# Layer hand-over from the layer-0 PLE phase into the layer-1 first feed-forward: slab splits and normalised-input preparation moved, plus removal of unused names

A Trainium2 kernel in raw Bass, reviewed for correctness before it was run.

## The reference

~~~python
import math
import jax, jax.numpy as jnp
from jax import lax
import numpy as np
D_MODEL = 1024
BATCH = 1
SEQ = 512
DEPTH = 2
DEC_BATCH = 8
DEC_SEQ = 1
PAST_LEN = 512
PAGE_SIZE = 128
N_MIXERS = 2
N_HEADS = 16
HEAD_DIM = D_MODEL // N_HEADS
D_FF = 2816
CONV_WIDTH = 31
D_PLE = 256
Q_BLOCK = 128
RMS_EPS = 1e-6
LN_EPS = 1e-5
LOGIT_BIAS_INIT = -7.0
N_ATTN_LAYERS = (DEPTH + 1) // 2
N_CONV_LAYERS = DEPTH // 2
kernel_name = "stickbreaking_conformer_macaron_step"
def rmsnorm(x, g):
    xf = x.astype(jnp.float32)
    y = xf * lax.rsqrt(jnp.mean(xf * xf, axis=-1, keepdims=True) + RMS_EPS) * g.astype(jnp.float32)
    return y.astype(x.dtype)
def layernorm(x, g, b):
    xf = x.astype(jnp.float32)
    mu = jnp.mean(xf, axis=-1, keepdims=True)
    var = jnp.mean(jnp.square(xf - mu), axis=-1, keepdims=True)
    y = (xf - mu) * lax.rsqrt(var + LN_EPS) * g.astype(jnp.float32) + b.astype(jnp.float32)
    return y.astype(x.dtype)
def swiglu(h, wg, wu, wd):
    return (jax.nn.silu(h @ wg) * (h @ wu)) @ wd
def qkv_project(h, w_qkv, q_gain, k_gain):
    B, T, _ = h.shape
    qkv = (h @ w_qkv).reshape(B, T, 3, N_HEADS, HEAD_DIM)
    q = rmsnorm(qkv[:, :, 0], q_gain)
    k = rmsnorm(qkv[:, :, 1], k_gain)
    return q, k, qkv[:, :, 2]
def sb_attend(q, k, v, bias, q_pos, k_pos):
    scale = 1.0 / math.sqrt(q.shape[-1])
    z = jnp.einsum('bqhd,bkhd->bhqk', q, k).astype(jnp.float32) * scale \
        + bias.astype(jnp.float32)[None, :, None, None]
    mask = k_pos[None, :] < q_pos[:, None]
    log_not = jnp.where(mask, jax.nn.log_sigmoid(-z), 0.0)
    after = lax.cumsum(log_not, axis=3, reverse=True) - log_not
    a = jnp.where(mask, jnp.exp(jax.nn.log_sigmoid(z) + after), 0.0)
    return jnp.einsum('bhqk,bkhd->bqhd', a.astype(v.dtype), v)
def sb_prompt(q, k, v, bias):
    B, T, H, Dh = q.shape
    nb = T // Q_BLOCK
    qb = q.reshape(B, nb, Q_BLOCK, H, Dh).transpose(1, 0, 2, 3, 4)
    pos = jnp.arange(T, dtype=jnp.int32)
    posb = pos.reshape(nb, Q_BLOCK)
    ob = lax.map(lambda a: sb_attend(a[0], k, v, bias, a[1], pos), (qb, posb))
    return ob.transpose(1, 0, 2, 3, 4).reshape(B, T, H, Dh)
def conv_module(h, buf, w_in, w_dw, b_dw, ln_g, ln_b, w_out):
    u = h @ w_in
    g = u[..., :D_MODEL] * jax.nn.sigmoid(u[..., D_MODEL:])
    xc = jnp.concatenate([buf.astype(g.dtype), g], axis=1)
    y = lax.conv_general_dilated(xc, w_dw[:, None, :].astype(xc.dtype), window_strides=(1,),
                                 padding='VALID', dimension_numbers=('NWC', 'WIO', 'NWC'),
                                 feature_group_count=D_MODEL) + b_dw
    y = jax.nn.silu(layernorm(y, ln_g, ln_b))
    return y @ w_out, xc[:, -(CONV_WIDTH - 1):]
def setup_inputs(seed: int = 0) -> dict:
    key = jax.random.key(seed)
    ks = iter(jax.random.split(key, 48))
    f32 = jnp.float32
    def nrm(shape, scale):
        return jax.random.normal(next(ks), shape, f32) * scale
    def gain(shape):
        return 1.0 + 0.05 * jax.random.normal(next(ks), shape, f32)
    n_pages = PAST_LEN // PAGE_SIZE
    n_used = DEC_BATCH * n_pages
    n_phys = n_used + max(1, n_used // 4)
    page_table = jax.random.permutation(next(ks), n_phys)[:n_used].reshape(DEC_BATCH, n_pages).astype(jnp.int32)
    return {
        "x_prompt": nrm((BATCH, SEQ, D_MODEL), 1.0),
        "x_sample": nrm((DEC_BATCH, DEC_SEQ, D_MODEL), 1.0),
        "cache_k": nrm((N_ATTN_LAYERS, n_phys, PAGE_SIZE, N_HEADS, HEAD_DIM), 1.0),
        "cache_v": nrm((N_ATTN_LAYERS, n_phys, PAGE_SIZE, N_HEADS, HEAD_DIM), 1.0),
        "state_conv": nrm((N_CONV_LAYERS, DEC_BATCH, CONV_WIDTH - 1, D_MODEL), 0.5),
        "page_table": page_table,
        "p_prompt": nrm((DEPTH, BATCH, SEQ, D_PLE), 1.0),
        "p_sample": nrm((DEPTH, DEC_BATCH, DEC_SEQ, D_PLE), 1.0),
        "norm_ffn1": gain((DEPTH, D_MODEL)),
        "ffn1_wg": nrm((DEPTH, D_MODEL, D_FF), D_MODEL ** -0.5),
        "ffn1_wu": nrm((DEPTH, D_MODEL, D_FF), D_MODEL ** -0.5),
        "ffn1_wd": nrm((DEPTH, D_FF, D_MODEL), D_FF ** -0.5),
        "norm_mix": gain((DEPTH, D_MODEL)),
        "attn_w_qkv": nrm((N_ATTN_LAYERS, D_MODEL, 3 * D_MODEL), D_MODEL ** -0.5),
        "attn_q_norm": gain((N_ATTN_LAYERS, HEAD_DIM)),
        "attn_k_norm": gain((N_ATTN_LAYERS, HEAD_DIM)),
        "attn_logit_bias": LOGIT_BIAS_INIT + nrm((N_ATTN_LAYERS, N_HEADS), 0.1),
        "attn_w_o": nrm((N_ATTN_LAYERS, D_MODEL, D_MODEL), D_MODEL ** -0.5),
        "conv_w_in": nrm((N_CONV_LAYERS, D_MODEL, 2 * D_MODEL), D_MODEL ** -0.5),
        "conv_w_dw": nrm((N_CONV_LAYERS, CONV_WIDTH, D_MODEL), CONV_WIDTH ** -0.5),
        "conv_b_dw": nrm((N_CONV_LAYERS, D_MODEL), 0.02),
        "conv_ln_g": gain((N_CONV_LAYERS, D_MODEL)),
        "conv_ln_b": nrm((N_CONV_LAYERS, D_MODEL), 0.02),
        "conv_w_out": nrm((N_CONV_LAYERS, D_MODEL, D_MODEL), D_MODEL ** -0.5),
        "norm_ffn2": gain((DEPTH, D_MODEL)),
        "ffn2_wg": nrm((DEPTH, D_MODEL, D_FF), D_MODEL ** -0.5),
        "ffn2_wu": nrm((DEPTH, D_MODEL, D_FF), D_MODEL ** -0.5),
        "ffn2_wd": nrm((DEPTH, D_FF, D_MODEL), D_FF ** -0.5),
        "norm_ple": gain((DEPTH, D_MODEL)),
        "ple_w_gate": nrm((DEPTH, D_MODEL, D_MODEL), D_MODEL ** -0.5),
        "ple_w_proj": nrm((DEPTH, D_PLE, D_MODEL), D_PLE ** -0.5),
    }
def reference(x_prompt, x_sample, cache_k, cache_v, state_conv, page_table, p_prompt, p_sample,
              norm_ffn1, ffn1_wg, ffn1_wu, ffn1_wd, norm_mix,
              attn_w_qkv, attn_q_norm, attn_k_norm, attn_logit_bias, attn_w_o,
              conv_w_in, conv_w_dw, conv_b_dw, conv_ln_g, conv_ln_b, conv_w_out,
              norm_ffn2, ffn2_wg, ffn2_wu, ffn2_wd, norm_ple, ple_w_gate, ple_w_proj):
    xp, xs = x_prompt, x_sample
    Bp, Tp, _ = xp.shape
    Bs, Ts, _ = xs.shape
    kp_l, vp_l, ks_l, vs_l, cp_l, cs_l = [], [], [], [], [], []
    for i in range(DEPTH):
        xp = xp + 0.5 * swiglu(rmsnorm(xp, norm_ffn1[i]), ffn1_wg[i], ffn1_wu[i], ffn1_wd[i])
        xs = xs + 0.5 * swiglu(rmsnorm(xs, norm_ffn1[i]), ffn1_wg[i], ffn1_wu[i], ffn1_wd[i])
        hp = rmsnorm(xp, norm_mix[i])
        hs = rmsnorm(xs, norm_mix[i])
        j = i // N_MIXERS
        if i % N_MIXERS == 0:
            bias = attn_logit_bias[j]
            qp, kp, vp = qkv_project(hp, attn_w_qkv[j], attn_q_norm[j], attn_k_norm[j])
            op = sb_prompt(qp, kp, vp, bias)
            qs, ks_, vs = qkv_project(hs, attn_w_qkv[j], attn_q_norm[j], attn_k_norm[j])
            past_k = cache_k[j][page_table].reshape(Bs, -1, N_HEADS, HEAD_DIM).astype(ks_.dtype)
            past_v = cache_v[j][page_table].reshape(Bs, -1, N_HEADS, HEAD_DIM).astype(vs.dtype)
            past = past_k.shape[1]
            k_all = jnp.concatenate([past_k, ks_], axis=1)
            v_all = jnp.concatenate([past_v, vs], axis=1)
            q_pos = past + jnp.arange(Ts, dtype=jnp.int32)
            k_pos = jnp.arange(past + Ts, dtype=jnp.int32)
            os_ = sb_attend(qs, k_all, v_all, bias, q_pos, k_pos)
            xp = xp + op.reshape(Bp, Tp, D_MODEL) @ attn_w_o[j]
            xs = xs + os_.reshape(Bs, Ts, D_MODEL) @ attn_w_o[j]
            kp_l.append(kp); vp_l.append(vp); ks_l.append(ks_); vs_l.append(vs)
        else:
            zero_buf = jnp.zeros((Bp, CONV_WIDTH - 1, D_MODEL), hp.dtype)
            mp, bufp = conv_module(hp, zero_buf, conv_w_in[j], conv_w_dw[j], conv_b_dw[j],
                                   conv_ln_g[j], conv_ln_b[j], conv_w_out[j])
            ms, bufs = conv_module(hs, state_conv[j], conv_w_in[j], conv_w_dw[j], conv_b_dw[j],
                                   conv_ln_g[j], conv_ln_b[j], conv_w_out[j])
            xp = xp + mp
            xs = xs + ms
            cp_l.append(bufp); cs_l.append(bufs)
        xp = xp + 0.5 * swiglu(rmsnorm(xp, norm_ffn2[i]), ffn2_wg[i], ffn2_wu[i], ffn2_wd[i])
        xs = xs + 0.5 * swiglu(rmsnorm(xs, norm_ffn2[i]), ffn2_wg[i], ffn2_wu[i], ffn2_wd[i])
        xp = xp + jax.nn.sigmoid(rmsnorm(xp, norm_ple[i]) @ ple_w_gate[i]) * (p_prompt[i].astype(xp.dtype) @ ple_w_proj[i])
        xs = xs + jax.nn.sigmoid(rmsnorm(xs, norm_ple[i]) @ ple_w_gate[i]) * (p_sample[i].astype(xs.dtype) @ ple_w_proj[i])
    new_k_prompt = jnp.stack(kp_l)
    new_v_prompt = jnp.stack(vp_l)
    new_k_sample = jnp.stack(ks_l)
    new_v_sample = jnp.stack(vs_l)
    new_conv_prompt = jnp.stack(cp_l)
    new_conv_sample = jnp.stack(cs_l)
    return (xp, xs, new_k_prompt, new_v_prompt, new_k_sample, new_v_sample, new_conv_prompt, new_conv_sample)
_drawn_inputs = setup_inputs
def setup_inputs(seed=0):
    import zlib
    import numpy as np
    out = dict(_drawn_inputs(seed))
    spreads = {}
    factors = {'attn_q_norm': 64.0,
     'attn_logit_bias': 64.0,
     'conv_b_dw': 3.374,
     'conv_ln_b': 6.621,
     'norm_ple': 4.886,
     'cache_v': 8.0,
     'attn_w_o': 8.0}
    for name, (base, spread) in spreads.items():
        noise = np.random.default_rng([zlib.crc32(name.encode()), seed]).standard_normal(out[name].shape)
        drawn = base * np.exp(spread * noise) if base else spread * noise
        out[name] = __import__('jax').numpy.asarray(drawn.astype(out[name].dtype))
    for name, factor in factors.items():
        out[name] = (out[name] * factor).astype(out[name].dtype)
    return out
~~~

## The kernel before

This version passed the check below.

Parts that the change does not touch are left out, as marked.

~~~python
from contextlib import ExitStack
import concourse.bass as bass
from concourse import mybir
F32 = mybir.dt.float32
F32R = mybir.dt.float32r
I32 = mybir.dt.int32
ACT = mybir.ActivationFunctionType
ALU = mybir.AluOpType
AX = mybir.AxisListType
ds = bass.ds
P = 128
D = 1024
KD = D // P
FF = 2816
KF = FF // P
KH = KF // 2
TP = 512
NT = TP // P
NS = 8
T = TP + NS
HALF = T // 2
NH = 16
HD = 64
NP = KD
PG = 4
TAPS = 31
PAD = TAPS - 1
TAPS_DVE, TAPS_ACT, TAPS_PE = 16, 12, 3
LAST_DVE, LAST_ACT, LAST_PE = 13, 8, 10
RING = 4
DP = 256
KP = DP // P
EPS = 1e-6
LN_EPS = 1e-5
SLAB = KH * P
LOG_EXP = "natural_log_exp_and_others"
NORMS = ("norm_ffn1", "norm_mix", "norm_ffn2", "norm_ple")
VECS = 11 * KD
def build(nc, io):
    ctx = ExitStack()
    with ctx:
        def sb(name, shape, dt=F32):
            return ctx.enter_context(nc.sbuf_tensor(name, shape, dt))
        def sem(name):
            return ctx.enter_context(nc.semaphore(name))
# ... lines 46 to 72 left out
        def phase_memory(*specs):
            with ExitStack() as stack:
                return [stack.enter_context(nc.sbuf_tensor(n, s, d)) for n, s, d in specs]
# ... lines 76 to 84 left out
            ("a_b", [P, 2 * (TP + 6 * P)], F32), ("kc", [P, PG, D], F32), ("vc", [P, PG, D], F32),
            ("zs", [P, PG, 2 * NS], F32), ("ls", [P, PG, 2 * NS], F32),
            ("sps", [P, PG, 2 * NS], F32), ("runs", [P, PG, 2 * NS], F32))
        q_all, = phase_memory(("q_all", [P, KD, T], F32))
        g_pad, tap_now, tap_prods, tap_sum, tap_own, diag0, diag1, g_last, st_rows, st, y, c_hi, c_lo, cv_tok = phase_memory(
            ("g_pad", [P, 2, PAD + TP], F32), ("tap_now", [P, 2, TAPS], F32), ("tap_prods", [P, RING, TP], F32),
            ("tap_sum", [P, 2, TP], F32), ("tap_own", [P, 2, TP], F32), ("diag0", [P, TAPS_PE, P], F32),
            ("diag1", [P, LAST_PE, P], F32), ("g_last", [P, KD, PAD + NS], F32), ("st_rows", [4 * PAD, 2, D], F32),
            ("st", [P, KD, NS, PAD], F32), ("y", [P, KD, T], F32), ("c_hi", [P, KD, T], F32R),
            ("c_lo", [P, KD, T], F32R), ("cv_tok", [PAD + NS, D], F32))
        p_hi, p_lo, pp, out_tok, outs_tok = phase_memory(
            ("p_hi", [P, KP, T], F32R), ("p_lo", [P, KP, T], F32R), ("pp", [P, KD, T], F32),
            ("out_tok", [P, 2, NT, P], F32), ("outs_tok", [NS, D], F32))
        ps = ctx.enter_context(nc.psum_tensor("ps", [P, 4, 2, 512], F32))
        q_f = sumsq
        q_raw, k_raw, v_f, qk_r = s_gate, s_up, s_act, s_prod
        k_tok = log_ms[:, 0:TP].rearrange("p (n f) -> p n f", n=NT)
        kvs_tok = square[0:NS, 1, 0:2 * P].rearrange("p (c f) -> p c f", c=2)
        q_bc = run[:, :, :].rearrange("p e t -> p (e t)")
        q_diag = l_b[:, 1, :, :].rearrange("p e t -> p (e t)")
        def halves(ap):
            return ap.rearrange("p (b n) -> p b n", b=2)
        def slot(s):
            return ps[:, s, :, 0:HALF]
        def flat(s, b=0):
            return ps[:, s, b, :]
        slab_in = [sem("slab_in0"), sem("slab_in1")]
        slab_hi = sem("slab_hi")
        slab_lo = sem("slab_lo")
        slab_used = sem("slab_used")
        evac = sem("evac")
        h_hi_ok = sem("h_hi_ok")
        h_lo_ok = sem("h_lo_ok")
        sq_ok = sem("sq_ok")
        acc_ok = sem("acc_ok")
        stat_mm = sem("stat_mm")
        log_ok = sem("log_ok")
        rms_ok = sem("rms_ok")
        act_fn = sem("act_fn")
        prod_ok = sem("prod_ok")
        a_hi_ok = sem("a_hi_ok")
        a_lo_ok = sem("a_lo_ok")
        const_ok = sem("const_ok")
        const_set = sem("const_set")
        first_in = [sem(f"first_in{n}") for n in range(6)]
        load_t = sem("load_t")
        vec_t = sem("vec_t")
        vec_ok = sem("vec_ok")
        p_in = sem("p_in")
        p_t = sem("p_t")
        p_hi_ok = sem("p_hi_ok")
        p_lo_ok = sem("p_lo_ok")
        pp_mm = sem("pp_mm")
        pp_ok = sem("pp_ok")
        prod_x = sem("prod_x")
        x_new = sem("x_new")
        at = {}
        slab = tile = norm = hid = xt = fn = pr = 0
        for layer in range(2):
            for name in (("load",) if layer == 0 else ()) + ("up1", "down1", "mix", "mixout", "up2", "down2", "ple"):
                at[name, layer] = dict(slab=slab, tile=tile, norm=norm, hid=hid, xt=xt, fn=fn)
                if name == "load":
                    tile += KD
                    xt += KD
                if name[:2] == "up":
                    slab += 2 * KF
                    tile += 2 * KF
                    fn += KF
                    hid += KF
                    norm += 1
                if name[:4] == "down":
                    slab += 2 * KD
                    tile += KD
# ... lines 158 to 168 left out
                if name == "ple":
# ... lines 170 to 173 left out
                    norm += 1
        def gain_col(layer, which, m):
            return gains[:, ds((which * 2 + layer) * KD + m, 1)]
        def load_slab(sp, n, j, src, kt):
            sp.wait_ge(slab_lo, n - 1)
            dst = w_raw[:, j, 0:kt * P].rearrange("p (k c) -> p k c", k=kt)
            sp.dma_start(dst, src).then_inc(slab_in[j], 16)
        def split_hi(act, n, half, j, cols=KD * P):
            act.wait_ge(slab_in[j], 16 * half + 16)
            act.wait_ge(slab_used, n - 1)
            act.activation(w_hi[:, j, 0:cols], w_raw[:, j, 0:cols], ACT.Copy).then_inc(slab_hi, 1)
        def split_lo(dve, n, j, cols=KD * P):
            dve.wait_ge(slab_hi, n + 1)
            dve.tensor_tensor(w_lo[:, j, 0:cols], w_raw[:, j, 0:cols], w_hi[:, j, 0:cols].bitcast(F32),
                              ALU.subtract).then_inc(slab_lo, 1)
        def products(pe, out, j, w0, kts, hi, lo, k0, first, last, wait_k=None, token_halves=(0, 1)):
            for k in kts:
                if wait_k is not None:
                    wait_k(k)
                w = slice(w0 + k * P, w0 + (k + 1) * P)
# ... lines 194 to 199 left out
        def x_post_act(act, at_, layer, which, m, m2):
            xm = x[:, ds(m, 1), :].rearrange("p a t -> p (a t)")
            if at_["xt"] or m > 1:
                act.wait_ge(acc_ok, at_["xt"] + m - 1)
            act.wait_ge(evac, at_["tile"] + m + 1)
            act.activation(h_hi[:, ds(m, 1), :].rearrange("p a t -> p (a t)"), xm, ACT.Copy,
                           scale=gain_col(layer, which, m)).then_inc(h_hi_ok, 1)
            act.activation(square[:, m2, :], xm, ACT.Square).then_inc(sq_ok, 1)
        def x_post_dve(dve, at_, layer, which, m):
            dve.wait_ge(h_hi_ok, at_["xt"] + m + 1)
            dve.scalar_tensor_tensor(h_lo[:, ds(m, 1), :].rearrange("p a t -> p (a t)"),
                                     x[:, ds(m, 1), :].rearrange("p a t -> p (a t)"), gain_col(layer, which, m),
                                     h_hi[:, ds(m, 1), :].rearrange("p a t -> p (a t)").bitcast(F32),
                                     ALU.mult, ALU.subtract).then_inc(h_lo_ok, 1)
        def x_add_pool(pool, at_, m, m2, first=False):
            pool.wait_ge(sq_ok, at_["xt"] + m + 1)
            if first:
                if at_["norm"]:
                    pool.wait_ge(stat_mm, at_["norm"])
                pool.tensor_copy(sumsq[:, :], square[:, m2, :]).then_inc(acc_ok, 1)
            else:
                pool.wait_ge(acc_ok, at_["xt"] + m)
                pool.tensor_tensor(sumsq[:, :], sumsq[:, :], square[:, m2, :], ALU.add).then_inc(acc_ok, 1)
        def stat_pe(pe, a):
            pe.wait_ge(acc_ok, a["xt"])
            for b in range(2):
                ins = pe.matmul(ps[:, 3, b, 0:HALF], ones[:, :], sumsq[:, b * HALF:(b + 1) * HALF],
                                start=True, stop=True)
            ins.then_inc(stat_mm, 1)
        def stat_act(act, a):
            act.preload_act_table_set(LOG_EXP)
            act.wait_ge(stat_mm, a["norm"] + 1)
            act.activation(halves(log_ms[:, :]), slot(3), ACT.Ln, scale=1.0 / D, bias=eps[:, 0:1]).then_inc(log_ok, 1)
            act.wait_ge(log_ok, a["norm"] + 1)
            act.activation(rms[:, :], log_ms[:, :], ACT.Exp, scale=-0.5).then_inc(rms_ok, 1)
        def scaled(dve, out, s, n):
            dve.wait_ge(slab_used, n + 1)
            dve.tensor_tensor(halves(out), slot(s), halves(rms[:, :]), ALU.mult).then_inc(evac, 1)
        def add_to_x(dve, s, n, m, factor):
            dve.wait_ge(slab_used, n + 1)
            xm = x[:, ds(m, 1), :].rearrange("p a (b n) -> p (a b) n", b=2)
            dve.scalar_tensor_tensor(xm, slot(s), factor, xm, ALU.mult, ALU.add).then_inc(evac, 1)
# ... lines 242 to 248 left out
        def silu_act(act, a, f):
            act.wait_ge(evac, a["tile"] + 2 * f + 1)
            act.activation(s_act[:, :], s_gate[:, :], ACT.Silu).then_inc(act_fn, 1)
        def hidden_hi_act(act, a, f):
            act.wait_ge(prod_ok, a["hid"] + f + 1)
            act.activation(a_hi[:, ds(f, 1), :].rearrange("p a t -> p (a t)"), s_prod[:, :],
                           ACT.Copy).then_inc(a_hi_ok, 1)
        def hidden_dve(dve, a, f):
            dve.wait_ge(act_fn, a["fn"] + f + 1)
            dve.wait_ge(evac, a["tile"] + 2 * f + 2)
            dve.tensor_tensor(s_prod[:, :], s_act[:, :], s_up[:, :], ALU.mult).then_inc(prod_ok, 1)
            dve.wait_ge(a_hi_ok, a["hid"] + f + 1)
            dve.tensor_tensor(a_lo[:, ds(f, 1), :].rearrange("p a t -> p (a t)"), s_prod[:, :],
                              a_hi[:, ds(f, 1), :].rearrange("p a t -> p (a t)").bitcast(F32),
                              ALU.subtract).then_inc(a_lo_ok, 1)
        def up_act(act, a, prev):
            n0 = a["slab"]
            for j in range(2):
                if n0:
                    split_hi(act, n0 + j, n0 // 2, j)
                elif j:
                    act.wait_ge(slab_in[j], 16)
                    act.activation(w_hi[:, j, 0:D], w_raw[:, j, 0:D], ACT.Copy).then_inc(slab_hi, 1)
                prev(j)
            for f in range(1, 2):
                split_hi(act, n0 + 2 * f, n0 // 2 + f, 0)
                stat_act(act, a)
                silu_act(act, a, f - 1)
                split_hi(act, n0 + 2 * f + 1, n0 // 2 + f, 1)
                hidden_hi_act(act, a, f - 1)
            with act.Fori(2, KF) as f:
                split_hi(act, n0 + 2 * f, n0 // 2 + f, 0)
                silu_act(act, a, f - 1)
                split_hi(act, n0 + 2 * f + 1, n0 // 2 + f, 1)
                hidden_hi_act(act, a, f - 1)
        def up_dve(dve, a, prev_evac, prev_lo):
            n0, t0 = a["slab"], a["tile"]
            for j in range(2):
                prev_evac(j)
                if n0 or j:
                    split_lo(dve, n0 + j, j)
                prev_lo(j)
            def step(f, s):
                scaled(dve, s_gate[:, :], s, n0 + 2 * f - 2)
                split_lo(dve, n0 + 2 * f, 0)
                scaled(dve, s_up[:, :], s + 1, n0 + 2 * f - 1)
                split_lo(dve, n0 + 2 * f + 1, 1)
                hidden_dve(dve, a, f - 1)
            dve.wait_ge(rms_ok, a["norm"] + 1)
            step(1, 0)
            with dve.Fori(1, KF // 2) as half:
                f = 2 * half
                step(f, 2)
                step(f + 1, 0)
        def up_pe(pe, a):
            n0, t0 = a["slab"], a["tile"]
            def gate_or_up(f, c, s, wait_h=False, free=None):
                pe.wait_ge(slab_lo, n0 + 2 * f + c + 1)
                pe.wait_ge(evac, t0 + 2 * f + c - 3 if free is None else free)
                wait_k = (lambda k: pe.wait_ge(h_lo_ok, a["xt"] - KD + k + 1)) if wait_h else None
                ins = products(pe, slot(s), c, 0, range(KD), h_hi, h_lo, 0, True, True, wait_k)
                ins.then_inc(slab_used, 1)
            gate_or_up(0, 0, 0, True, t0 - 1)
            pe.wait_ge(evac, t0)
            stat_pe(pe, a)
            gate_or_up(0, 1, 1, False, t0)
            gate_or_up(1, 0, 2, False, t0)
            pe.wait_ge(rms_ok, a["norm"] + 1)
            gate_or_up(1, 1, 3, False, t0)
            with pe.Fori(1, KF // 2) as half:
# ... lines 319 to 323 left out
        def to_x_sp(sp, a, spt, w, loaded=0):
            n0 = a["slab"]
            with sp.Fori(loaded // 2, KD * spt // 2) as step:
                m = 2 // spt * step
                for j in range(2):
                    src = slab_src(w, m, j * KH, KH) if spt == 2 else slab_src(w, m + j)
                    load_slab(sp, n0 + spt * m + j, j, src, KH if spt == 2 else KD)
        def to_x_act(act, a, spt, layer, which, prev):
            n0, cols = a["slab"], (KH if spt == 2 else KD) * P
            for j in range(2) if prev else ():
# ... lines 334 to 347 left out
            else:
                with act.Fori(1, KD // 2) as u:
                    for j in range(2):
                        split_hi(act, n0 + 2 * u + j, n0 // 2 + u, j, cols)
                        post(2 * u + j - 2, j)
        def to_x_dve(dve, a, spt, layer, which, factor, prev_evac, prev_lo):
            n0, cols = a["slab"], (KH if spt == 2 else KD) * P
            for j in range(2) if prev_lo else ():
# ... lines 356 to 383 left out
        def down_pe(pe, a, hidden):
            n0, t0 = a["slab"], a["tile"]
            with pe.Fori(0, KD // 2) as half:
                m = 2 * half
                for s in range(2):
                    pe.wait_ge(evac, t0 + m + s - 1)
                    for c in range(2):
                        pe.wait_ge(slab_lo, n0 + 2 * (m + s) + c + 1)
                        pe.wait_ge(a_lo_ok, hidden + KH * (c + 1))
                        products(pe, slot(s), c, 0, range(KH), a_hi, a_lo, c * KH, c == 0, c == 1).then_inc(slab_used, 1)
        L = at["load", 0]
        def load_sp(sp):
            sp.dma_start(x_tok[:, :, :], io["x_prompt"][0].rearrange("(n p) f -> p n f", p=P)).then_inc(first_in[0], 16)
            sp.dma_start(xs_tok[:, :], io["x_sample"].rearrange("b a f -> (b a) f")).then_inc(first_in[0], 16)
            for which, name in enumerate(NORMS):
                r = which * 2 * KD
                sp.dma_start(vec_rows[r:r + 2 * KD, :], io[name].rearrange("l (k p) -> (l k) p", p=P)).then_inc(first_in[1], 16)
            for c, name in enumerate(("conv_b_dw", "conv_ln_g", "conv_ln_b")):
                r = (8 + c) * KD
                sp.dma_start(vec_rows[r:r + KD, :], io[name][0].rearrange("(k p) -> k p", p=P)).then_inc(first_in[1], 16)
            sp.dma_start(tap_rows[:, :, :], io["conv_w_dw"][0].rearrange("w (k p) -> (w k) p", p=P).rearrange(
                "(a r) p -> r a p", a=2)).then_inc(first_in[1], 16)
            for j, w in ((0, io["ffn1_wg"]), (1, io["ffn1_wu"])):
                sp.dma_start(w_raw[:, j, 0:KD * P].rearrange("p (k c) -> p k c", k=KD),
                             slab_src(w[0], 0)).then_inc(slab_in[j], 16)
            for half in range(2):
                for c, name in enumerate(("attn_q_norm", "attn_k_norm")):
                    sp.dma_start(qk_gain[half * HD:(half + 1) * HD, c:c + 1],
                                 io[name].rearrange("a d -> d a")).then_inc(first_in[2], 16)
            sp.dma_start(bias[0:1, :], io["attn_logit_bias"]).then_inc(first_in[2], 16)
            sp.dma_start(pages[:, :], io["page_table"].rearrange("(a b) g -> a (b g)", a=1)).then_inc(first_in[3], 16)
            load_p(sp, 0)
        def load_p(sp, layer):
# ... lines 417 to 435 left out
        def load_pe(pe):
            pe.wait_ge(const_ok, 1)
            pe.wait_ge(first_in[0], 32)
            def turned(m):
                if m >= 2:
# ... lines 441 to 445 left out
            turned(1)
            pe.wait_ge(first_in[1], 16 * 8)
            pe.transpose(ps[:, 2, 0, 0:VECS], vec_rows[:, :], ident[0:VECS, 0:VECS])
            R = TAPS * KD // 2
# ... lines 450 to 454 left out
            pe.wait_ge(const_ok, 5)
            pe.wait_ge(first_in[2], 16 * 5)
            pe.matmul(ps[:, 2, 1, 0:NH], ones[0:1, :], bias[0:1, :], start=True, stop=True).then_inc(vec_t, 1)
        def load_dve(dve):
# ... lines 459 to 472 left out
            dve.tensor_copy(bias[:, :], ps[:, 2, 1, 0:NH]).then_inc(vec_ok, 1)
            dve.tensor_scalar(qk_gain[:, 0:1], qk_gain[:, 0:1], HD ** -0.5, None, ALU.mult).then_inc(vec_ok, 1)
        def load_act(act):
            act.preload_act_table_set(LOG_EXP)
            act.wait_ge(vec_ok, 1)
            for m in range(KD - 1):
                x_post_act(act, L, 0, 0, m, m % 2)
                if m == 3:
                    act.wait_ge(slab_in[0], 16)
                    act.activation(w_hi[:, 0, 0:D], w_raw[:, 0, 0:D], ACT.Copy).then_inc(slab_hi, 1)
        def nothing(j):
            pass
        def after_to_x(a, spt, layer, which, factor):
            def act_part(act):
                def run_(j):
                    m = KD - 2 + j
                    if spt == 1 or j == 1:
                        x_post_act(act, a, layer, which, m, m % 2)
                return run_
            def dve_evac(dve):
                def run_(j):
                    m = KD - 2 + j
                    if spt == 1 or j == 1:
                        add_to_x(dve, m % 2, a["slab"] + spt * (m + 1) - 1, m, factor)
                return run_
            def dve_lo(dve):
                def run_(j):
                    if spt == 1 or j == 1:
                        x_post_dve(dve, a, layer, which, KD - 2 + j)
                return run_
            return act_part, dve_evac, dve_lo
        def after_up(a):
            def act_part(act):
                return lambda j: (silu_act, hidden_hi_act)[j](act, a, KF - 1)
            def dve_evac(dve):
                return lambda j: scaled(dve, (s_gate, s_up)[j][:, :], 2 + j, a["slab"] + 2 * KF - 2 + j)
            def dve_lo(dve):
                return lambda j: hidden_dve(dve, a, KF - 1) if j else None
            return act_part, dve_evac, dve_lo
        def after_load():
            def act_part(act):
                def run_(j):
                    if j == 0:
                        x_post_act(act, L, 0, 0, KD - 1, 1)
                return run_
            return act_part, (lambda dve: nothing), (lambda dve: lambda j: x_post_dve(dve, L, 0, 0, KD - 1) if j == 0 else None)
        M = at["mix", 0]
        k_cache_in = [sem(f"k_cache_in{g}") for g in range(PG)]
        v_cache_in = [sem(f"v_cache_in{g}") for g in range(PG)]
        q_here = sem("q_here")
        sq_qk = sem("sq_qk")
        head_mm = sem("head_mm")
        head_log = sem("head_log")
        head_r = sem("head_r")
        qk_ok = sem("qk_ok")
        diag_ok = sem("diag_ok")
        kt_mm = sem("kt_mm")
        vt_mm = sem("vt_mm")
        kt_ok = sem("kt_ok")
        vt_ok = sem("vt_ok")
        k_out = sem("k_out")
# ... lines 534 to 556 left out
        FIRST = (P, P, 0)
        STAGE_AT = (0, 2 * 3 * P, 4 * 3 * P)
        TILES = (((2, P, 2 * P), (3, 3 * P, 3 * P)), ((1, P, P),), ((0, 0, 0),))
# ... lines 560 to 570 left out
        def attn_sp(sp):
# ... lines 572 to 582 left out
            for m in range(NP):
                load_slab(sp, n0 + m, m % 2, qkv_src(0, m), KD)
            sp.wait_ge(first_in[3], 16)
            sp.wait_ge(slab_used, n0)
            for g in range(PG):
                k_page(0, g)
# ... lines 589 to 606 left out
        def attn_pe(pe):
            n0, t0 = M["slab"], M["tile"]
            def part(n, j, s, kts, wait_k=None):
                return products(pe, slot(s), j, 0, kts, h_hi, h_lo, 0, kts[0] == 0, kts[-1] == KD - 1, wait_k)
            def whole(n, j, wait_k=None):
                pe.wait_ge(slab_lo, n + 1)
                pe.wait_ge(evac, t0 - n0 + n - 1)
                part(n, j, j, range(KD), wait_k).then_inc(slab_used, 1)
            def head_sums(m, c, s):
                pe.wait_ge(sq_qk, m + 1)
# ... lines 617 to 619 left out
                ins.then_inc(head_mm, 1)
            whole(n0, 0, lambda k: pe.wait_ge(h_lo_ok, M["xt"] - KD + k + 1))
            pe.wait_ge(evac, t0)
            stat_pe(pe, M)
            whole(n0 + 1, 1)
            head_sums(0, 0, 2)
            whole(n0 + 2, 0)
            pe.wait_ge(rms_ok, M["norm"] + 1)
            head_sums(1, 1, 3)
            whole(n0 + 3, 1)
# ... lines 630 to 656 left out
            def pair(hp, more):
                def chunk(c):
# ... lines 659 to 665 left out
                    if more:
                        ins = part(n, s, s, range(c % 4 * 2, c % 4 * 2 + 2))
                        if c % 4 == 3:
                            ins.then_inc(slab_used, 1)
                    else:
                        if c == 0:
# ... lines 672 to 1065 left out
        C = at["mix", 1]
# ... lines 1067 to 1118 left out
        def conv_pe(pe):
# ... lines 1120 to 1149 left out
            R = 4 * PAD
# ... lines 1151 to 1192 left out
        CO = at["mixout", 1]
# ... lines 1194 to 1263 left out
        def conv_act(act, prev):
# ... lines 1265 to 1328 left out
            for k in range(KD):
# ... lines 1330 to 1332 left out
                act.wait_ge(c_fn, k + 1)
                act.activation(c_hi[:, k, :], y[:, k, :], ACT.Copy).then_inc(c_hi_ok, 1)
        def conv_dve(dve, prev_evac, prev_lo):
            n0, t0 = C["slab"], C["tile"]
# ... lines 1337 to 1340 left out
            dve.memset(g_pad[:, :, 0:PAD], 0.0).then_inc(state_ok, 1)
            dve.wait_ge(rms_ok, C["norm"] + 1)
            def state():
                for s in range(2):
# ... lines 1345 to 1360 left out
            def gated(k, j):
                dve.wait_ge(act_fn, C["fn"] + k + 1)
                dve.wait_ge(evac, t0 + 2 * k + 2)
                dve.tensor_tensor(g_pad[:, j, PAD:PAD + TP], s_up[:, 0:TP], s_act[:, 0:TP], ALU.mult).then_inc(g_ok, 1)
                dve.tensor_tensor(g_last[:, ds(k, 1), :].rearrange("p a t -> p (a t)"), s_up[:, TP - PAD:T],
                                  s_act[:, TP - PAD:T], ALU.mult).then_inc(g_ok, 1)
            def own_taps(k, j, ws):
                for w in ws:
# ... lines 1369 to 1385 left out
            def finish(k, j):
                yk = y[:, ds(k, 1), :].rearrange("p a t -> p (a t)")
                dve.wait_ge(tap_ok, TAPS_DVE * k + share(k)[0])
                dve.tensor_tensor(tap_own[:, j, :], tap_own[:, j, :], s_prod[:, 0:TP], ALU.add).then_inc(y_ok, 1)
                dve.wait_ge(g_ok, 3 * k + 3)
                dve.wait_ge(ys_ok, 2)
# ... lines 1392 to 1396 left out
            CUT = 4
# ... lines 1398 to 1436 left out
            for k in range(KD):
                dve.wait_ge(ysq_ok, k + 1)
                dve.scalar_tensor_tensor(y[:, k, :], y[:, k, :], -1.0, s_up[:, :], ALU.mult, ALU.mult).then_inc(yn_ok, 1)
                if k:
                    conv_lo(dve, k - 1)
# ... lines 1442 to 1492 left out
        def ple_pe(pe, a, layer):
# ... lines 1494 to 1499 left out
            for m in range(KD):
# ... lines 1501 to 1506 left out
                for k in range(KP):
                    w = slice((k * 4 + q) * P, (k * 4 + q + 1) * P)
                    for n, (wt, mv) in enumerate(((w_hi, p_hi), (w_hi, p_lo), (w_lo, p_hi))):
                        for b in range(2):
                            ins = pe.matmul(ps[:, m % 2, b, 0:HALF], wt[:, g, w], mv[:, k, b * HALF:(b + 1) * HALF],
                                            start=k == 0 and n == 0, stop=k == KP - 1 and n == 2)
                ins.then_inc(slab_used if q == 3 else pp_mm, 1)
            def gate(m, s, wait_h=False):
                pe.wait_ge(slab_lo, n0 + 3 + m)
                pe.wait_ge(evac, t0 + KD + m - 1)
                wait_k = (lambda k: pe.wait_ge(h_lo_ok, at["down2", layer]["xt"] + k + 1)) if wait_h else None
                products(pe, slot(s), s, 0, range(KD), h_hi, h_lo, 0, True, True, wait_k).then_inc(slab_used, 1)
            def turned(m):
                pe.wait_ge(x_new, KD + m + 1)
                pe.wait_ge(y_tok, 2 * m - 2) if m > 1 else None
                for n in range(NT):
                    pe.transpose(ps[:, 2 + m % 2, 0, n * P:(n + 1) * P], x[:, m, n * P:(n + 1) * P], ident[:, :])
# ... lines 1524 to 1531 left out
            else:
                pe.wait_ge(rms_ok, a["norm"] + 1)
                for m in range(2, KD):
                    gate(m, m % 2)
# ... lines 1536 to 1539 left out
        def ple_act(act, a, layer, prev):
            n0 = a["slab"]
            split_hi(act, n0, n0 // 2, 0)
            for k in range(KP):
                act.wait_ge(p_t, KP * layer + k + 1)
                act.activation(p_hi[:, k, 0:TP], ps[:, 2 + k, 0, :], ACT.Copy).then_inc(p_hi_ok, 1)
                act.activation(p_hi[:, k, TP:T], ps[:, 2 + k, 1, 0:NS], ACT.Copy).then_inc(p_hi_ok, 1)
            prev(0)
            split_hi(act, n0 + 1, n0 // 2, 1)
# ... lines 1549 to 1552 left out
            def sigmoid(m):
                act.wait_ge(evac, a["tile"] + KD + m + 1)
                act.activation(s_act[:, :], s_gate[:, :], ACT.Sigmoid).then_inc(act_fn, 1)
            def finish(m):
                if layer == 0:
                    act.wait_ge(x_new, m + 1)
                    act.wait_ge(acc_ok, a["xt"] + m - 1)
                    act.activation(square[:, m % 2, :], x[:, m, :],
                                   ACT.Square).then_inc(sq_ok, 1)
                else:
                    act.wait_ge(y_mm, m + 1)
                    if m >= 2:
                        act.wait_ge(y_out[m % 2], 16 * (m // 2))
                    act.activation(out_tok[:, m % 2, :, :].rearrange("p n f -> p (n f)"), ps[:, 2 + m % 2, 0, :],
                                   ACT.Copy).then_inc(y_tok, 1)
                    act.activation(outs_tok[:, m * P:(m + 1) * P], ps[0:NS, 2 + m % 2, 1, 0:P], ACT.Copy).then_inc(y_tok, 1)
            for m in range(KD):
                if m < KD - 2:
                    split_hi(act, n0 + 4 + m, n0 // 2 + 2 + m // 2, m % 2)
                sigmoid(m)
                if layer == 0:
                    finish(m)
                elif m >= 4:
                    finish(m - 4)
            if layer == 1:
                for m in range(4, KD):
                    finish(m)
        def ple_dve(dve, a, layer, prev_evac, prev_lo):
            n0, t0 = a["slab"], a["tile"]
            prev_evac(0)
            prev_evac(1)
            split_lo(dve, n0, 0)
            for k in range(KP):
                for c, (lo, hi, src) in enumerate(((p_lo[:, k, 0:TP], p_hi[:, k, 0:TP], ps[:, 2 + k, 0, :]),
                                                   (p_lo[:, k, TP:T], p_hi[:, k, TP:T], ps[:, 2 + k, 1, 0:NS]))):
                    dve.wait_ge(p_hi_ok, 2 * (KP * layer + k) + c + 1)
                    dve.tensor_tensor(lo, src, hi.bitcast(F32), ALU.subtract).then_inc(p_lo_ok, 1)
            split_lo(dve, n0 + 1, 1)
            prev_lo(0)
            prev_lo(1)
            for m in range(KD):
                g, q = divmod(m, 4)
                dve.wait_ge(slab_used, n0 + g + 1) if q == 3 else dve.wait_ge(pp_mm, 6 * layer + 3 * g + q + 1)
                dve.tensor_copy(halves(pp[:, m, :]), slot(m % 2)).then_inc(evac, 1)
                if q == 3:
                    split_lo(dve, n0 + 2 + g, g)
            dve.wait_ge(rms_ok, a["norm"] + 1)
            for m in range(KD):
                scaled(dve, s_gate[:, :], m % 2, n0 + 2 + m)
                if m < KD - 2:
                    split_lo(dve, n0 + 4 + m, m % 2)
                dve.wait_ge(act_fn, a["fn"] + m + 1)
                dve.tensor_tensor(s_prod[:, :], s_act[:, :], pp[:, m, :], ALU.mult).then_inc(prod_x, 1)
                dve.wait_ge(prod_x, KD * layer + m + 1)
                dve.tensor_tensor(x[:, m, :], x[:, m, :], s_prod[:, :], ALU.add).then_inc(x_new, 1)
        def ple_pool(pool, a):
            for m in range(KD):
                x_add_pool(pool, a, m, m % 2, m == 0)
        def after_ple(a):
            def act_part(act):
                def run_(j):
                    if j == 0:
                        act.wait_ge(slab_used, a["slab"] + 2 + KD)
                        for m in range(KD):
                            act.activation(h_hi[:, m, :], x[:, m, :], ACT.Copy,
                                           scale=gain_col(1, 0, m)).then_inc(h_hi_ok, 1)
                return run_
            def dve_lo(dve):
                return lambda j: [x_post_dve(dve, a, 1, 0, m) for m in range(KD)] if j == 0 else None
            return act_part, (lambda dve: nothing), dve_lo
        block = ctx.enter_context(nc.Block())
        LAYERS = range(2)
        @block.sync
        def _(sp):
            load_sp(sp)
            for layer in LAYERS:
                up_sp(sp, at["up1", layer], layer, io["ffn1_wg"], io["ffn1_wu"])
                to_x_sp(sp, at["down1", layer], 2, io["ffn1_wd"][layer])
                if layer == 0:
                    attn_sp(sp)
                    to_x_sp(sp, at["mixout", 0], 1, io["attn_w_o"][0], loaded=2)
                else:
                    conv_sp(sp)
                    conv_out_sp(sp)
                    conv_tail_sp(sp)
# ... lines 1638 to 1648 left out
            add_squares_pool(pool, L)
            for layer in LAYERS:
                add_squares_pool(pool, at["down1", layer])
                (attn_pool, conv_pool)[layer](pool)
                add_squares_pool(pool, at["mixout", layer])
                add_squares_pool(pool, at["down2", layer])
                if layer == 0:
                    ple_pool(pool, at["ple", 0])
        after = {}
        for layer in LAYERS:
            after["up1", layer] = after_up(at["up1", layer])
            after["up2", layer] = after_up(at["up2", layer])
            after["down1", layer] = after_to_x(at["down1", layer], 2, layer, 1, 0.5)
            after["mixout", layer] = after_to_x(at["mixout", layer], 1, layer, 2, 1.0)
            after["down2", layer] = after_to_x(at["down2", layer], 2, layer, 3, 0.5)
        before_up1 = (after_load(), after_ple(at["ple", 0]))
        @block.scalar
        def _(act):
            load_act(act)
            for layer in LAYERS:
                up_act(act, at["up1", layer], before_up1[layer][0](act))
                to_x_act(act, at["down1", layer], 2, layer, 1, after["up1", layer][0](act))
                (attn_act, conv_act)[layer](act, after["down1", layer][0](act))
                if layer == 0:
                    act.wait_ge(k_out, 32 * NP)
                    act.wait_ge(v_out, 32 * NP)
                    to_x_act(act, at["mixout", 0], 1, 0, 2, None)
                else:
                    conv_out_act(act)
                    act.wait_ge(conv_out, 96)
                up_act(act, at["up2", layer], after["mixout", layer][0](act))
                to_x_act(act, at["down2", layer], 2, layer, 3, after["up2", layer][0](act))
                ple_act(act, at["ple", layer], layer, after["down2", layer][0](act))
        @block.vector
        def _(dve):
            load_dve(dve)
            for layer in LAYERS:
                up_dve(dve, at["up1", layer], before_up1[layer][1](dve), before_up1[layer][2](dve))
                to_x_dve(dve, at["down1", layer], 2, layer, 1, 0.5, after["up1", layer][1](dve), after["up1", layer][2](dve))
                (attn_dve, conv_dve)[layer](dve, after["down1", layer][1](dve), after["down1", layer][2](dve))
                if layer == 0:
                    to_x_dve(dve, at["mixout", 0], 1, 0, 2, 1.0, None, None)
                else:
                    conv_out_dve(dve)
                up_dve(dve, at["up2", layer], after["mixout", layer][1](dve), after["mixout", layer][2](dve))
                to_x_dve(dve, at["down2", layer], 2, layer, 3, 0.5, after["up2", layer][1](dve), after["up2", layer][2](dve))
                ple_dve(dve, at["ple", layer], layer, after["down2", layer][1](dve), after["down2", layer][2](dve))
        @block.tensor
        def _(pe):
            load_pe(pe)
            for layer in LAYERS:
                U1, U2 = at["up1", layer], at["up2", layer]
                up_pe(pe, U1)
# ... lines 1702 to 1710 left out
_INS = ("x_prompt", "x_sample", "cache_k", "cache_v", "state_conv", "page_table", "p_prompt", "p_sample",
# ... lines 1712 to 1714 left out
_OUTS = (("y_prompt", (1, 512, 1024)), ("y_sample", (8, 1, 1024)),
# ... lines 1716 to 1718 left out
def kernel(**inputs):
# ... lines 1720 to 1725 left out
    for name in _INS:
        a = _np.ascontiguousarray(inputs[name])
        arrays[f"in_{name}"] = a
        io[name] = nc.dram_tensor(f"in_{name}", a.shape, _mybir.dt.from_np(a.dtype), kind="ExternalInput").ap()
    for name, shape in _OUTS:
        io[name] = nc.dram_tensor(f"out_{name}", shape, _mybir.dt.float32, kind="ExternalOutput").ap()
# ... lines 1732 to 1735 left out
~~~

## The change

The last gate tiles of the layer-0 PLE phase leave the scalar and vector engines with room to prepare layer 1's first feed-forward. The change splits the first two weight slabs of that feed-forward, and builds its `h_hi`/`h_lo` input, inside `ple_act` and `ple_dve`, starting before the last sigmoid. `up_act` and `up_dve` then skip their own prologue for layer 1, and `after_ple` goes away. Names and semaphores that nothing uses are dropped.

~~~diff
--- before.py
+++ after.py
@@ -96,9 +96,9 @@
             ("p_hi", [P, KP, T], F32R), ("p_lo", [P, KP, T], F32R), ("pp", [P, KD, T], F32),
             ("out_tok", [P, 2, NT, P], F32), ("outs_tok", [NS, D], F32))
         ps = ctx.enter_context(nc.psum_tensor("ps", [P, 4, 2, 512], F32))
         q_f = sumsq
-        q_raw, k_raw, v_f, qk_r = s_gate, s_up, s_act, s_prod
+        k_raw, v_f, qk_r = s_up, s_act, s_prod
         k_tok = log_ms[:, 0:TP].rearrange("p (n f) -> p n f", n=NT)
         kvs_tok = square[0:NS, 1, 0:2 * P].rearrange("p (c f) -> p c f", c=2)
         q_bc = run[:, :, :].rearrange("p e t -> p (e t)")
         q_diag = l_b[:, 1, :, :].rearrange("p e t -> p (e t)")
@@ -125,22 +125,21 @@
         a_hi_ok = sem("a_hi_ok")
         a_lo_ok = sem("a_lo_ok")
         const_ok = sem("const_ok")
         const_set = sem("const_set")
-        first_in = [sem(f"first_in{n}") for n in range(6)]
+        first_in = [sem(f"first_in{n}") for n in range(4)]
         load_t = sem("load_t")
         vec_t = sem("vec_t")
         vec_ok = sem("vec_ok")
         p_in = sem("p_in")
         p_t = sem("p_t")
         p_hi_ok = sem("p_hi_ok")
         p_lo_ok = sem("p_lo_ok")
         pp_mm = sem("pp_mm")
-        pp_ok = sem("pp_ok")
         prod_x = sem("prod_x")
         x_new = sem("x_new")
         at = {}
-        slab = tile = norm = hid = xt = fn = pr = 0
+        slab = tile = norm = hid = xt = fn = 0
         for layer in range(2):
             for name in (("load",) if layer == 0 else ()) + ("up1", "down1", "mix", "mixout", "up2", "down2", "ple"):
                 at[name, layer] = dict(slab=slab, tile=tile, norm=norm, hid=hid, xt=xt, fn=fn)
                 if name == "load":
@@ -262,9 +261,9 @@
                               a_hi[:, ds(f, 1), :].rearrange("p a t -> p (a t)").bitcast(F32),
                               ALU.subtract).then_inc(a_lo_ok, 1)
         def up_act(act, a, prev):
             n0 = a["slab"]
-            for j in range(2):
+            for j in range(2) if prev else ():
                 if n0:
                     split_hi(act, n0 + j, n0 // 2, j)
                 elif j:
                     act.wait_ge(slab_in[j], 16)
@@ -282,9 +281,9 @@
                 split_hi(act, n0 + 2 * f + 1, n0 // 2 + f, 1)
                 hidden_hi_act(act, a, f - 1)
         def up_dve(dve, a, prev_evac, prev_lo):
             n0, t0 = a["slab"], a["tile"]
-            for j in range(2):
+            for j in range(2) if prev_lo else ():
                 prev_evac(j)
                 if n0 or j:
                     split_lo(dve, n0 + j, j)
                 prev_lo(j)
@@ -514,9 +513,9 @@
                 def run_(j):
                     if j == 0:
                         x_post_act(act, L, 0, 0, KD - 1, 1)
                 return run_
-            return act_part, (lambda dve: nothing), (lambda dve: lambda j: x_post_dve(dve, L, 0, 0, KD - 1) if j == 0 else None)
+            return act_part, lambda dve: lambda j: x_post_dve(dve, L, 0, 0, KD - 1) if j == 0 else None
         M = at["mix", 0]
         k_cache_in = [sem(f"k_cache_in{g}") for g in range(PG)]
         v_cache_in = [sem(f"v_cache_in{g}") for g in range(PG)]
         q_here = sem("q_here")
@@ -1565,16 +1564,26 @@
                         act.wait_ge(y_out[m % 2], 16 * (m // 2))
                     act.activation(out_tok[:, m % 2, :, :].rearrange("p n f -> p (n f)"), ps[:, 2 + m % 2, 0, :],
                                    ACT.Copy).then_inc(y_tok, 1)
                     act.activation(outs_tok[:, m * P:(m + 1) * P], ps[0:NS, 2 + m % 2, 1, 0:P], ACT.Copy).then_inc(y_tok, 1)
+            def next_h(m):
+                act.activation(h_hi[:, m, :], x[:, m, :], ACT.Copy, scale=gain_col(1, 0, m)).then_inc(h_hi_ok, 1)
             for m in range(KD):
-                if m < KD - 2:
+                if m < KD - 2 or layer == 0 and m < KD - 1:
                     split_hi(act, n0 + 4 + m, n0 // 2 + 2 + m // 2, m % 2)
+                if layer == 0 and m == KD - 1:
+                    act.wait_ge(slab_used, n0 + 2 + KD)
+                    next_h(0)
+                    next_h(1)
                 sigmoid(m)
                 if layer == 0:
                     finish(m)
                 elif m >= 4:
                     finish(m - 4)
+            if layer == 0:
+                for m in range(2, KD):
+                    next_h(m)
+                split_hi(act, n0 + 3 + KD, (n0 + 3 + KD) // 2, 1)
             if layer == 1:
                 for m in range(4, KD):
                     finish(m)
         def ple_dve(dve, a, layer, prev_evac, prev_lo):
@@ -1598,29 +1607,24 @@
                     split_lo(dve, n0 + 2 + g, g)
             dve.wait_ge(rms_ok, a["norm"] + 1)
             for m in range(KD):
                 scaled(dve, s_gate[:, :], m % 2, n0 + 2 + m)
-                if m < KD - 2:
+                if m < KD - 2 or layer == 0 and m < KD - 1:
                     split_lo(dve, n0 + 4 + m, m % 2)
+                if layer == 0 and m == KD - 1:
+                    x_post_dve(dve, a, 1, 0, 0)
+                    x_post_dve(dve, a, 1, 0, 1)
                 dve.wait_ge(act_fn, a["fn"] + m + 1)
                 dve.tensor_tensor(s_prod[:, :], s_act[:, :], pp[:, m, :], ALU.mult).then_inc(prod_x, 1)
                 dve.wait_ge(prod_x, KD * layer + m + 1)
                 dve.tensor_tensor(x[:, m, :], x[:, m, :], s_prod[:, :], ALU.add).then_inc(x_new, 1)
+            if layer == 0:
+                for m in range(2, KD):
+                    x_post_dve(dve, a, 1, 0, m)
+                split_lo(dve, n0 + 3 + KD, 1)
         def ple_pool(pool, a):
             for m in range(KD):
                 x_add_pool(pool, a, m, m % 2, m == 0)
-        def after_ple(a):
-            def act_part(act):
-                def run_(j):
-                    if j == 0:
-                        act.wait_ge(slab_used, a["slab"] + 2 + KD)
-                        for m in range(KD):
-                            act.activation(h_hi[:, m, :], x[:, m, :], ACT.Copy,
-                                           scale=gain_col(1, 0, m)).then_inc(h_hi_ok, 1)
-                return run_
-            def dve_lo(dve):
-                return lambda j: [x_post_dve(dve, a, 1, 0, m) for m in range(KD)] if j == 0 else None
-            return act_part, (lambda dve: nothing), dve_lo
         block = ctx.enter_context(nc.Block())
         LAYERS = range(2)
         @block.sync
         def _(sp):
@@ -1660,14 +1664,14 @@
             after["up2", layer] = after_up(at["up2", layer])
             after["down1", layer] = after_to_x(at["down1", layer], 2, layer, 1, 0.5)
             after["mixout", layer] = after_to_x(at["mixout", layer], 1, layer, 2, 1.0)
             after["down2", layer] = after_to_x(at["down2", layer], 2, layer, 3, 0.5)
-        before_up1 = (after_load(), after_ple(at["ple", 0]))
+        load_act_part, load_lo_part = after_load()
         @block.scalar
         def _(act):
             load_act(act)
             for layer in LAYERS:
-                up_act(act, at["up1", layer], before_up1[layer][0](act))
+                up_act(act, at["up1", layer], load_act_part(act) if layer == 0 else None)
                 to_x_act(act, at["down1", layer], 2, layer, 1, after["up1", layer][0](act))
                 (attn_act, conv_act)[layer](act, after["down1", layer][0](act))
                 if layer == 0:
                     act.wait_ge(k_out, 32 * NP)
@@ -1682,9 +1686,9 @@
         @block.vector
         def _(dve):
             load_dve(dve)
             for layer in LAYERS:
-                up_dve(dve, at["up1", layer], before_up1[layer][1](dve), before_up1[layer][2](dve))
+                up_dve(dve, at["up1", layer], nothing, load_lo_part(dve) if layer == 0 else None)
                 to_x_dve(dve, at["down1", layer], 2, layer, 1, 0.5, after["up1", layer][1](dve), after["up1", layer][2](dve))
                 (attn_dve, conv_dve)[layer](dve, after["down1", layer][1](dve), after["down1", layer][2](dve))
                 if layer == 0:
                     to_x_dve(dve, at["mixout", 0], 1, 0, 2, 1.0, None, None)
~~~

## The check

The check is the build for the chip, then a run in the instruction-level simulator with its race detector on. The run must end, and the outputs must be finite and agree with the reference within bounds. The ways it can end:

A. it passes
B. a data race: two accesses to the same memory (SBUF, PSUM or DRAM) that nothing orders, a PSUM bank conflict among them
C. a semaphore race: a wait that different increments can meet, or an increment or clear that is not ordered with a wait and can change what the wait sees
D. deadlock or hang: instructions wait on each other for ever, whether the build finds the cycle, the simulator stops, or the run times out
E. NaN or inf turns up in an output or on the way
F. wrong values: finite, but they differ from the reference by more than the check allows
G. a read of memory that was never written or still holds another tile's data, or an access out of bounds
H. the build refuses the kernel: no space, an operand or instruction that the hardware rules do not allow, or a check of the builder such as low-precision accumulation
I. the chip stops the program with an error

## The review, before the run

**Slab numbers.** With 44 slabs for up, 16 for down, 24 for qkv and 8 for the output projection, layer-0 PLE starts at n0 = 152. It owns 152–161, so layer 1's `up1` starts at 162.
- The new trip m = 6 calls `split_hi(act, n0 + 4 + m, n0 // 2 + 2 + m // 2, m % 2)`, which is slab 162, half 81, buffer 0.
- The tail calls slab n0+3+KD = 163, half 163//2 = 81, buffer 1.
- These are the arguments the old `up_act` prologue passed. `slab_hi` and `slab_lo` still rise once per slab, in slab order, because `up_act` and `up_dve` skip their loop when given `None`.

**w_hi, w_lo and w_raw reuse.** Slab 162 waits for `slab_used` ≥ 161, which means gate 6 (slab 160, same buffer) is finished. Slab 163 waits for 162, which means gate 7 is finished. `split_lo` follows through `slab_hi`. The load of 162 waits for `slab_lo` ≥ 161 and that of 163 for 162, both met during the PLE loop. Safe.

**h_hi.** Gates 0–7 read it. `act.wait_ge(slab_used, n0 + 2 + KD)` waits for 162, so all eight gates are done before `next_h(0)`. Safe.

**h_lo.** `x_post_dve` waits on `h_hi_ok`, and DVE has itself passed `scaled(7)`, which needs the same `slab_used` count. Safe.

**x.** `next_h(0)` and `next_h(1)` come after `finish(6)`, which waited `x_new` ≥ 7. `next_h(2..7)` come after `finish(7)`, which waited 8. DVE's re-read of its own x write is ordered through ACT: `x_new`, then `h_hi_ok`, then the wait in `x_post_dve`. The add into `x[:, 7, :]` comes after the reads of columns 0 and 1. Safe.

**Circular waits at m = 6.** ACT needs gate 6. Gate 6 needs `scaled(4)` and `split_lo(160)`, both earlier in DVE. DVE does `scaled(6)` before it waits for `slab_hi` 163, so the `evac` that `sigmoid(6)` needs is already on its way. No cycle.

**Circular waits at m = 7.** ACT needs gate 7. Gate 7 needs `evac` t0+14 (`scaled(5)`) and `slab_lo` 162 (DVE at m = 5). DVE does `scaled(7)`, then waits for the first two `h_hi`. ACT issues those before `sigmoid(7)`, and DVE waits for `act_fn` only after both `x_post_dve` calls. No cycle.

**PE in layer 1.** The first gate waits `slab_lo` 163, `evac` t0'-1 (`scaled(6)`, slot 0 free), and `h_lo_ok` per k. `ple["xt"]` equals the layer-1 `up1` `xt` minus KD, so the per-k counts match the eight increments. `stat_pe` comes after `evac` t0', so `rms` is not rewritten while `scaled(7)` reads it. `gate_or_up(0, 1, ...)` needs `slab_lo` 164, which is DVE's final `split_lo`; nothing ahead of that waits on PE beyond gate 7.

**square, sumsq, s_gate, s_act.** `finish`, `x_add_pool` and the sigmoid handshake keep their counts. The Copies added between sigmoids touch none of these four buffers. Per the Trainium skill, "ScalarE: Activation LUTs", copy is in every table set, so no wrong table is read.

**Layer 0 and up2.** Layer 0 passes `nothing` and a real `prev_lo`, so its prologue runs as before. `up2` still gets real callables. `after_load` now returns two items and is unpacked into two. Layer-1 PLE conditions reduce to the old ones.

**Numerics.** Same operations, operands and gains; only their position changes.

**Least trust.** Two things rest on lines not shown. One is the sync engine between the PLE loads and `up_sp` of layer 1: slab 162 must now arrive before `sigmoid(6)`, so any wait there on the end of PLE would hang. A reload of the p rows would naturally wait only on the early `p_t` transposes. The other is the removed names (`q_raw`, `pp_ok`, `pr`, `first_in[4]`, `first_in[5]`). No visible line uses them; a leftover use would stop the build.

Chances: A 91%, B 2%, C 1%, D 3%, E 0.5%, F 1%, G 0.5%, H 1%, I 0%.

Forecast: A.

## The result

The version passed the check.

## Which parts matter

Each of these was run through the same check:

- the change without its part at lines 100 to 129 (from `q_raw, k_raw, v_f, qk_r = s_gate, s_up, s_act, s_prod`) of the kernel before: passed the check
- the change without its part at lines 1569 to 1604 (from `for m in range(KD):`) of the kernel before: deadlocked ("DeadlockException: Deadlock detected! / simulate(): machine quiescent with 12 timeline(s) still parked — deadlock: /   core 0 I-12598: parked on SemWait { wait: SyncWait { sync_type: semaphore, id: 103, ant_name: Some("slab_lo"), wait_mode: sem_ge_reg, wait_value: None, wait_reg: Some("SP_tmp_1214") }, receive_overhead_ns: 0 }")
- the change without its part at lines 1608 to 1622 (from `def ple_pool(pool, a):`) of the kernel before: deadlocked ("DeadlockException: Deadlock detected! / simulate(): machine quiescent with 46 timeline(s) still parked — deadlock: /   core 0 I-1227: parked on SemWait { wait: SyncWait { sync_type: semaphore, id: 103, ant_name: Some("slab_lo"), wait_mode: sem_ge_reg, wait_value: None, wait_reg: Some("SP_tmp_1224") }, receive_overhead_ns: 0 }")

## Why

The change moves work that layer 1's `up_act` and `up_dve` used to do into the end of layer-0 PLE. For it to hold, every moved increment must still happen exactly once, and no buffer may be overwritten while gates 0–7 still use it. Slabs are counted below from PLE's own n0: PLE owns n0 to n0+9, and layer 1's first two slabs are n0+10 and n0+11.

**Increment counts.** The new trip m = 6 splits slab `n0 + 4 + m`, which is n0+10. The tail splits `n0 + 3 + KD`, which is n0+11. ACT's `next_h` and DVE's `x_post_dve` each run for all eight m, two inside trip 7 and six after the loop. Since `up_act` and `up_dve` get `None` in layer 1, nothing is counted twice.

Two left-out runs show that these moved parts are required.

- **Without the part at 1569–1604**, ACT issues no `next_h` and neither engine splits n0+10.
  - DVE stops in its tail at the first `x_post_dve`, which waits for `h_hi_ok`. ACT's next increment of that semaphore lies beyond its own stop.
  - By the code, ACT stops in `up_act` at the split of n0+12, because SP's load of that slab waits for `slab_lo` ≥ n0+11 and only n0+10 have been counted.
  - The message shows a wait on `slab_lo` with an SP register. It prints no value, so the exact trip is inferred.
- **Without the part at 1608–1622**, DVE prepares `h_lo` for m = 0 and 1 only and never splits n0+11.
  - DVE goes on to `up_dve` and waits for `rms_ok`.
  - PE's first gate, earlier in PE's code than `stat_pe`, waits for the third `h_lo_ok`, which DVE would issue only past that wait.
  - ACT's split of n0+12 needs that gate's `slab_used`, and `stat_act` comes after the split.
  - The printed `slab_lo` wait fits SP's load of n0+13.

**Weight buffers.** `split_hi` waits for `slab_used` ≥ n−1. For n0+10 that is n0+9, which means gate 6, the last user of buffer 0, is done. For n0+11 it is n0+10, which means gate 7 is done.

**h_hi and h_lo.** `act.wait_ge(slab_used, n0 + 2 + KD)` waits for gate 7 before `next_h(0)`. DVE's `scaled` at m = 7 waits for the same count before its first `x_post_dve`. Without the ACT wait, `next_h(0)` could overwrite `h_hi` under gate 7, since the split at m = 6 vouches only for gate 6 (not run).

**x.** `next_h(0)` and `next_h(1)` follow `finish(6)`, which waited for `x_new` ≥ 7. The other six follow `finish(7)`, which waited for 8. DVE's own reads of x come back through `h_hi_ok`.

**Cross waits in trip 7.** DVE waits for the first two `h_hi_ok` before its last add into x. ACT issues them before `sigmoid(7)` and `finish(7)`. Moving them below `finish(7)` would close a cycle: ACT would wait for `x_new` 8 while DVE waited for `h_hi_ok` (not run).

**Removed names.** The full version builds and passes, so no code that the build runs still uses them. The version that keeps those at lines 100–129 passes too, so that cleanup has no effect on the result.

The evidence does not test any single wait, the guards in `up_act` and `up_dve` alone, or whether the earlier start saves time.

## On a chip

The pass does not show whether the earlier preparation makes the kernel faster, nor whether the `F32R` high and low parts give the same sums on silicon; nothing shown settles either. The ordering itself rests on the semaphores in the code; the Trainium skill, "VectorE: DVE Perf Modes", reports stale reads even between two consecutive Vector instructions that pass data without one.

## The review in hindsight

The forecast was right. The deciding step was the pairing of moved work with skipped work: "`slab_hi` and `slab_lo` still rise once per slab, in slab order, because `up_act` and `up_dve` skip their loop when given `None`". In both left-out runs that deadlocked, the loop is still skipped while part of the moved work is missing.

The trip-7 check was equally needed: "ACT issues those before `sigmoid(7)`, and DVE waits for `act_fn` only after both `x_post_dve` calls" rules out the cycle that the interleaving invites. The wait for slab count 162 was correctly read as covering all eight gates.

The two places given least trust, the sync engine's loads between the phases and the removed names, were reasonable to flag. The pass closes both. No real flaw appears in the argument.

## What to carry to other kernels

When a phase's prologue is moved into the end of the phase before it, list every semaphore the prologue raised and confirm that the new place raises each the same number of times, in the same order, on every engine. Here, leaving out either of two parts of the moved work ended in deadlock. Then check that each early write waits for the last reader in the old phase, and that no engine's new wait stands before an increment that another engine needs in order to reach the increment waited for.
